# A change to a kernel

A Trainium2 kernel in Tile for eight cores. Each change is traced through the code before it is run; then its result is given, and at the end why.

## The reference

~~~python
import jax, jax.numpy as jnp
from jax import lax
import numpy as np
D_MODEL = 1024
BATCH = 1
SEQ = 2048
DEPTH = 1
CHUNK = 64
HEAD_DIM = 64
N_HEADS_SB = 4
N_HEADS_CH = 8
CONV_CH = 256
CONV_WIDTH = 3
N_PREV_CHUNKS = 8
BAND = (N_PREV_CHUNKS + 1) * CHUNK
REL_CLIP = 128
Q_BLOCK = 128
D_SB = N_HEADS_SB * HEAD_DIM
D_CH = N_HEADS_CH * HEAD_DIM
D_MIX = D_SB + D_CH + CONV_CH
D_IN = 3 * D_SB + 3 * D_CH + 3 * CONV_CH
N_OUT_GROUPS = D_MIX // HEAD_DIM
D_FF = ((8 * D_MODEL // 3 + 255) // 256) * 256
EPS = 1e-6
kernel_name = "hybrid_stickbreak_chunkattn_shortconv_block"
def rmsnorm(x, w):
    xf = x.astype(jnp.float32)
    y = xf * lax.rsqrt(jnp.mean(xf * xf, axis=-1, keepdims=True) + EPS)
    return (y * w.astype(jnp.float32)).astype(x.dtype)
def group_rmsnorm(y, w):
    b, s, _ = y.shape
    yg = y.astype(jnp.float32).reshape(b, s, N_OUT_GROUPS, HEAD_DIM)
    yg = yg * lax.rsqrt(jnp.mean(yg * yg, axis=-1, keepdims=True) + EPS)
    return (yg.reshape(b, s, D_MIX) * w.astype(jnp.float32)).astype(y.dtype)
def to_heads(t):
    b, s, _ = t.shape
    return t.reshape(b, s, -1, HEAD_DIM).transpose(0, 2, 1, 3)
def from_heads(t):
    b, h, s, d = t.shape
    return t.transpose(0, 2, 1, 3).reshape(b, s, h * d)
def stick_breaking_attention(q, k, v):
    b, h, s, d = q.shape
    n = s // Q_BLOCK
    qb = (q.astype(jnp.float32) * (d ** -0.5)).reshape(b, h, n, Q_BLOCK, d)
    kb = k.astype(jnp.float32).reshape(b, h, n, Q_BLOCK, d)
    vb = v.astype(jnp.float32).reshape(b, h, n, Q_BLOCK, d)
    idx = jnp.arange(Q_BLOCK)
    after_mat = (idx[:, None] > idx[None, :]).astype(jnp.float32)
    diag_mask = idx[None, :] < idx[:, None]
    out = jnp.zeros((b, h, n, Q_BLOCK, d), jnp.float32)
    carry = jnp.zeros((b, h, n, Q_BLOCK), jnp.float32)
    for o in range(n):
        z = jnp.einsum('bhnqd,bhnkd->bhnqk', qb[:, :, o:], kb[:, :, :n - o])
        log_rest = jax.nn.log_sigmoid(-z)
        if o == 0:
            log_rest = jnp.where(diag_mask, log_rest, 0.0)
        after = jnp.einsum('bhnqj,js->bhnqs', log_rest, after_mat) + carry[:, :, o:, :, None]
        w = jnp.exp(jax.nn.log_sigmoid(z) + after)
        if o == 0:
            w = jnp.where(diag_mask, w, 0.0)
        out = out.at[:, :, o:].add(jnp.einsum('bhnqk,bhnkd->bhnqd', w, vb[:, :, :n - o]))
        carry = carry.at[:, :, o:].add(jnp.sum(log_rest, axis=-1))
    return out.reshape(b, h, s, d).astype(v.dtype)
def chunked_relpos_attention(q, k, v, rel_bias):
    b, h, s, d = q.shape
    nc = s // CHUNK
    pad = N_PREV_CHUNKS * CHUNK
    qc = (q.astype(jnp.float32) * (d ** -0.5)).reshape(b, h, nc, CHUNK, d)
    kpad = jnp.pad(k, ((0, 0), (0, 0), (pad, 0), (0, 0))).reshape(b, h, nc + N_PREV_CHUNKS, CHUNK, d)
    vpad = jnp.pad(v, ((0, 0), (0, 0), (pad, 0), (0, 0))).reshape(b, h, nc + N_PREV_CHUNKS, CHUNK, d)
    band_idx = jnp.arange(nc)[:, None] + jnp.arange(N_PREV_CHUNKS + 1)[None, :]
    kb = kpad[:, :, band_idx].reshape(b, h, nc, BAND, d).astype(jnp.float32)
    vb = vpad[:, :, band_idx].reshape(b, h, nc, BAND, d).astype(jnp.float32)
    scores = jnp.einsum('bhcqd,bhckd->bhcqk', qc, kb)
    p = jnp.arange(CHUNK)[:, None]
    m = jnp.arange(BAND)[None, :]
    rel = jnp.clip(N_PREV_CHUNKS * CHUNK + p - m, -REL_CLIP, REL_CLIP) + REL_CLIP
    bias = rel_bias.astype(jnp.float32)[:, rel]
    valid = jnp.repeat(band_idx >= N_PREV_CHUNKS, CHUNK, axis=1)
    scores = jnp.where(valid[None, None, :, None, :], scores + bias[None, :, None], -jnp.inf)
    probs = jax.nn.softmax(scores, axis=-1)
    out = jnp.einsum('bhcqk,bhckd->bhcqd', probs, vb)
    return out.reshape(b, h, s, d).astype(v.dtype)
def short_conv_mixer(gate_b, gate_c, xc, conv_w):
    hc = gate_c * xc
    y = lax.conv_general_dilated(
        hc, conv_w[:, None, :].astype(hc.dtype), window_strides=(1,),
        padding=[(CONV_WIDTH - 1, 0)], dimension_numbers=('NWC', 'WIO', 'NWC'),
        feature_group_count=CONV_CH)
    return gate_b * y
def swiglu(x, w_gate, w_up, w_down):
    return (jax.nn.silu(x @ w_gate) * (x @ w_up)) @ w_down
def setup_float32(seed: int = 0) -> dict:
    key = jax.random.key(0)
    ks = jax.random.split(key, 14)
    f32 = jnp.float32
    def gain(k, n):
        return 1.0 + 0.02 * jax.random.normal(k, (DEPTH, n), f32)
    return {
        "x": jax.random.normal(ks[0], (BATCH, SEQ, D_MODEL), f32),
        "attn_norm_w": gain(ks[1], D_MODEL),
        "w_in": jax.random.normal(ks[2], (DEPTH, D_MODEL, D_IN), f32) * D_MODEL ** -0.5,
        "q_norm_w": gain(ks[3], HEAD_DIM),
        "k_norm_w": gain(ks[4], HEAD_DIM),
        "rel_bias": 0.1 * jax.random.normal(ks[5], (DEPTH, N_HEADS_CH, 2 * REL_CLIP + 1), f32),
        "conv_w": jax.random.normal(ks[6], (DEPTH, CONV_WIDTH, CONV_CH), f32) * CONV_WIDTH ** -0.5,
        "out_norm_w": gain(ks[7], D_MIX),
        "w_out": jax.random.normal(ks[8], (DEPTH, D_MIX, D_MODEL), f32) * D_MIX ** -0.5,
        "ffn_norm_w": gain(ks[9], D_MODEL),
        "w_gate": jax.random.normal(ks[10], (DEPTH, D_MODEL, D_FF), f32) * D_MODEL ** -0.5,
        "w_up": jax.random.normal(ks[11], (DEPTH, D_MODEL, D_FF), f32) * D_MODEL ** -0.5,
        "w_down": jax.random.normal(ks[12], (DEPTH, D_FF, D_MODEL), f32) * D_FF ** -0.5,
    }
def reference_float32(x, attn_norm_w, w_in, q_norm_w, k_norm_w, rel_bias, conv_w, out_norm_w,
              w_out, ffn_norm_w, w_gate, w_up, w_down):
    widths = [D_SB] * 3 + [D_CH] * 3 + [CONV_CH] * 3
    split_points = [int(v) for v in np.cumsum(widths)[:-1]]
    for l in range(DEPTH):
        h = rmsnorm(x, attn_norm_w[l])
        proj = h @ w_in[l]
        (q_a, k_a, v_a, q_b, k_b, v_b, g_b, g_c, x_c) = jnp.split(proj, split_points, axis=-1)
        y_sb = from_heads(stick_breaking_attention(to_heads(q_a), to_heads(k_a), to_heads(v_a)))
        qh = rmsnorm(to_heads(q_b), q_norm_w[l])
        kh = rmsnorm(to_heads(k_b), k_norm_w[l])
        y_ch = from_heads(chunked_relpos_attention(qh, kh, to_heads(v_b), rel_bias[l]))
        y_cv = short_conv_mixer(g_b, g_c, x_c, conv_w[l])
        y = group_rmsnorm(jnp.concatenate([y_sb, y_ch, y_cv], axis=-1), out_norm_w[l])
        x = x + y @ w_out[l]
        x = x + swiglu(rmsnorm(x, ffn_norm_w[l]), w_gate[l], w_up[l], w_down[l])
    return x
_drawn_inputs = setup_float32
def setup_float32(seed=0):
    import zlib
    import numpy as np
    out = dict(_drawn_inputs(seed))
    spreads = {}
    factors = {'q_norm_w': 4.525,
     'k_norm_w': 5.723,
     'out_norm_w': 3.726,
     'ffn_norm_w': 5.106,
     'rel_bias': 3.528}
    for name, (base, spread) in spreads.items():
        noise = np.random.default_rng([zlib.crc32(name.encode()), seed]).standard_normal(out[name].shape)
        drawn = base * np.exp(spread * noise) if base else spread * noise
        out[name] = __import__('jax').numpy.asarray(drawn.astype(out[name].dtype))
    for name, factor in factors.items():
        out[name] = (out[name] * factor).astype(out[name].dtype)
    return out
def setup_inputs():
    return {k: jnp.asarray(v).astype(jnp.bfloat16) for k, v in setup_float32(0).items()}
def reference(**inputs):
    out = reference_float32(**{k: v.astype(jnp.float32) for k, v in inputs.items()})
    return jax.tree.map(lambda v: v.astype(jnp.bfloat16), out)
~~~

## The kernel

This version passes the check below.

~~~python
from contextlib import ExitStack
import numpy as np
import concourse.bass as bass
import concourse.tile as tile
from concourse import mybir
from concourse.kernels.custom_comms.operand import get_peer_info
from concourse.libnrt import TRN2_NUM_CORES_PER_NODE, ArmIdentity
ARMS = [ArmIdentity(k, n=TRN2_NUM_CORES_PER_NODE) for k in range(TRN2_NUM_CORES_PER_NODE)]
AT = {a.logical: a.pa for a in ARMS}
BF = mybir.dt.bfloat16
FP = mybir.dt.float32
HF = mybir.dt.float16
AF = mybir.ActivationFunctionType
OP = mybir.AluOpType
AX = mybir.AxisListType
EPS = 1e-6
GROUPS = [list(range(8))]
NEG = -30000.0
def input_shard_spec():
    chip = ("core_a", "core_b", "hbm")
    return {"rel_bias": (None, chip, None), "x": (None, chip, None)}
def kernel(tc, ins, outs):
    nc = tc.nc
    out = outs[0]
    def dep(after, before):
        tc.add_manual_dep(
            after.ins, before.ins.name,
            mybir.DependencyInfo(mybir.DependencyClass.NoSync, mybir.DependencyReason.DATA),
            reason="order",
        )
    state = {"load": None, "phase": []}
    def act_phase(name):
        ld = nc.scalar.preload_act_table_set(name)
        for i in state["phase"]:
            dep(ld, i)
        state["load"] = ld
        state["phase"] = [ld]
    def act(*a, **k):
        i = nc.scalar.activation(*a, **k)
        dep(i, state["load"])
        state["phase"].append(i)
        return i
    with (
        tc.sbuf_pool(name="const", bufs=1) as cp,
        tc.sbuf_pool(name="wts", bufs=1) as wp,
        tc.sbuf_pool(name="act", bufs=1) as ap,
        tc.sbuf_pool(name="work", bufs=2) as kp,
        tc.tile_pool(name="dram", bufs=1, space=bass.MemoryType.DRAM) as dp,
        tc.psum_pool(name="ps", bufs=1) as pp,
        tc.manual_schedule(engines={mybir.EngineType.PE, mybir.EngineType.Activation, mybir.EngineType.DVE}),
    ):
        g = nc.gpsimd
        v = nc.vector
        mm = nc.tensor.matmul
        KQ, V0, VW = 384, 384, 132
        HAL = KQ + 2 * VW
        MSG = HAL + 4
        def et(name, dt=FP):
            return pp.tile([128, 512 if dt == FP else 1024], dt, name=name, tag="e", bufs=6)
        def ot(name):
            return pp.tile([128, 512], FP, name=name, tag="o", bufs=2)
        def rows(a):
            return a.rearrange("(r p) -> r p", p=128)
        onw = ins["out_norm_w"]
        prm0 = cp.tile([8, 128], BF, name="prm0")
        prq = cp.tile([1, 128], BF, name="prq")
        prm = cp.tile([32, 128], BF, name="prm")
        prh = cp.tile([1, 128], BF, name="prh")
        rbrow = cp.tile([1, 384], BF, name="rbrow")
        rbt = cp.tile([1, 384], BF, name="rbt")
        ident = cp.tile([128, 128], BF, name="ident")
        identh = cp.tile([128, 128], HF, name="identh")
        zer = cp.tile([128, 512], BF, name="zer")
        g.memset(ident[:], 0.0)
        g.affine_select(out=ident[:], in_=ident[:], pattern=[[-1, 128]], compare_op=OP.not_equal, fill=1.0, base=0, channel_multiplier=1)
        v.memset(zer[:], 0.0)
        v.memset(prm[:], 0.0)
        v.memset(rbt[:], 0.0)
        act_phase("natural_log_exp_and_others")
        nc.scalar.dma_start(out=prq[:, 0:64], in_=ins["q_norm_w"][0:1, :])
        nc.scalar.dma_start(out=prq[:, 64:128], in_=ins["k_norm_w"][0:1, :])
        nc.scalar.dma_start(out=rbrow[0:1, 0:257], in_=ins["rel_bias"][0, 0:1, :])
        x = ins["x"]
        xr = ap.tile([128, 2, 1024], BF, name="xr")
        for t in range(2):
            nc.sync.dma_start(out=xr[:, t, :], in_=x[0, t * 128:(t + 1) * 128, :])
        nc.sync.dma_start(out=prm0[:], in_=rows(ins["attn_norm_w"][0, :]))
        pidg = g.partition_id()
        table = np.zeros((8, 128, 16), np.float32)
        for c in range(8):
            if c < 7:
                table[c, :, 8 + c + 1] = 1.0
            table[c, :, 1] = float(c % 2)
            table[c, :, 2] = 1.0 - float(c % 2)
            table[c, :, 3] = float((c // 2) % 2)
            table[c, :, 4] = 1.0 - float((c // 2) % 2)
            for i in range(2):
                table[c, 64 + 2 * c + i, 5 + i] = -1.0
                table[c, 96 + 2 * c + i, 5 + i] = -1.0
        tab = nc.inline_tensor(table, name="core_table")
        ct = cp.tile([128, 16], FP, name="ct")
        v.tensor_copy(out=identh[:], in_=ident[:])
        g.dma_start(out=ct[:], in_=tab[bass.ds(pidg, 1), :, :].rearrange("c p n -> (c p) n"))
        w_in = ins["w_in"][0].rearrange("(k p) n -> p k n", p=128)
        wi = {}
        def w8(shape, name):
            return wp.tile(shape, BF, name=name, tag="w8", bufs=9)
        def ldw(*parts):
            t = w8([128, 8, 512], "wi")
            o = 0
            for a, n in parts:
                nc.sync.dma_start(out=t[:, :, o:o + n], in_=w_in[:, :, a:a + n])
                for q in range(0, n, 64):
                    wi[a + q] = (t, o + q)
                o += n
        def wcol(k, c0, n):
            t, o = wi[c0]
            return t[:, k, o:o + n]
        ldw((0, 512))
        ldw((768, 256), (1280, 256))
        ldw((1024, 256), (1536, 256))
        ldw((1792, 512))
        ldw((512, 256), (2304, 256))
        ldw((2560, 512))
        anti = cp.tile([128, 128], BF, name="anti")
        blk = cp.tile([128, 128], BF, name="blk")
        wm65 = cp.tile([65, 128], BF, name="wm65")
        negT = cp.tile([128, 128], HF, name="negT")
        dmask = kp.tile([128, 128], FP, name="dmask", tag="b2", bufs=4)
        farm = cp.tile([128, 64], BF, name="farm")
        fark = cp.tile([128, 64], BF, name="fark")
        cw = cp.tile([128, 144], HF, name="cw")
        H = cp.tile([128, 256], BF, name="H")
        def sel(t, base, pat, cm, cmp, fill):
            g.affine_select(out=t[:], in_=t[:], pattern=pat, compare_op=cmp, fill=fill, base=base, channel_multiplier=cm)
        g.memset(anti[:], 0.0)
        sel(anti, -127, [[1, 128]], 1, OP.not_equal, 1.0)
        g.memset(negT[:], -1.0)
        sel(negT, 0, [[-1, 128]], 1, OP.is_ge, 0.0)
        g.memset(dmask[:], 1.0)
        sel(dmask, 0, [[1, 128]], -1, OP.is_gt, 0.0)
        srcA = ap.tile([128, 8, MSG], HF, name="srcA", tag="t8a", bufs=1)
        recvA = ap.tile([128, 8, MSG], HF, name="recvA", tag="t11", bufs=1)
        qa = ap.tile([128, 2048], HF, name="qa")
        ka = ap.tile([128, 2048], HF, name="ka")
        mp = ap.tile([128, 16, 65], BF, name="mp")
        mx = cp.tile([128, 16], FP, name="mx")
        mxd = cp.tile([128, 16], FP, name="mxd")
        g.memset(mp[:], 0.0)
        g.memset(wm65[0:64, :], 1.0 / 64)
        g.memset(wm65[64:65, :], EPS)
        g.memset(farm[0:64, :], 0.0)
        g.memset(farm[64:128, :], NEG)
        g.memset(fark[0:64, :], NEG)
        g.memset(fark[64:128, :], 0.0)
        g.memset(cw[:], 0.0)
        g.memset(cw[:, 64:80], 1.0)
        g.memset(cw[:, 96:112], 1.0)
        g.memset(qa[64:128, :], 0.0)
        g.memset(ka[64:128, :], 0.0)
        g.memset(ka[64:65, :], 1.0)
        g.dma_start(out=prm[8:16, :], in_=rows(ins["ffn_norm_w"][0, :]))
        g.dma_start(out=prm[16:24, :], in_=rows(onw[0, :]))
        g.dma_start(out=prm[24:30, :], in_=ins["conv_w"][0].rearrange("w (r p) -> (w r) p", p=128))
        g.dma_start(out=prh[0:1, 0:64], in_=onw[0:1, bass.ds(pidg * 64 + 256, 64)])
        g.dma_start(out=prh[0:1, 64:128], in_=onw[0:1, bass.ds((pidg // 2) * 64, 64)])
        cols = cp.tile([128, 40], FP, name="cols")
        nw = cp.tile([128, 8], FP, name="nw")
        pw = et("pw")
        def warm(n, cnt=512):
            for _ in range(n):
                mm(pw[:, 0:cnt], lhsT=zer[:, 0:128], rhs=zer[:, 0:cnt], start=True, stop=True)
        warm(9)
        xT = ap.tile([128, 8, 256], HF, name="xT", tag="t4a", bufs=1)
        def rms_sq(src, n, d, tag):
            junk = kp.tile([128, 1024], BF, name="junk", tag="b2", bufs=4)
            st = kp.tile([128, 4], FP, name="st" + tag, bufs=4)
            h = d // 2
            v.tensor_tensor_reduce(out=junk[0:n, h:d], in0=src[:, h:d], in1=src[:, h:d], scale=1.0 / d, scalar=EPS,
                                   op0=OP.mult, op1=OP.add, accum_out=st[0:n, 3:4])
            return st, junk
        def rms_rows(src, n, d, st, junk):
            h = d // 2
            act(junk[0:n, 0:h], src[:, 0:h], AF.Square, accum_out=st[0:n, 0:1])
            act(st[0:n, 1:2], st[0:n, 0:1], AF.Ln, bias=st[0:n, 3:4], scale=1.0 / d)
            act(st[0:n, 2:3], st[0:n, 1:2], AF.Exp, scale=-0.5)
            return st[0:n, 2:3]
        def bcol(c0, n, m):
            return cols[:, c0:c0 + n].unsqueeze(2).to_broadcast([128, n, m])
        xss = []
        pt = et("pt", BF)
        nc.tensor.transpose(pt[:, 0:8], prm0[:, :], ident[0:8, 0:8])
        sqx = [rms_sq(xr[:, t, :], 128, 1024, "x") for t in range(2)]
        for t in range(2):
            r = rms_rows(xr[:, t, :], 128, 1024, *sqx[t])
            xs = kp.tile([128, 1024], HF, name="xs", tag="b2", bufs=4)
            v.tensor_scalar(out=xs[:], in0=xr[:, t, :], scalar1=r, scalar2=None, op0=OP.mult)
            xss.append(xs)
            if t == 0:
                v.tensor_copy(out=nw[:], in_=pt[:, 0:8])
        for t in range(2):
            px = et("px", HF)
            for k in range(8):
                nc.tensor.transpose(px[:, k * 128:(k + 1) * 128], xss[t][:, k * 128:(k + 1) * 128], identh[:])
            warm(3)
            nk = 5
            v.tensor_tensor(out=xT[:, 0:nk, t * 128:(t + 1) * 128], in0=px[:, 0:nk * 128].rearrange("p (k n) -> p k n", k=nk),
                            in1=nw[:, 0:nk].unsqueeze(2).to_broadcast([128, nk, 128]), op=OP.mult)
            for k in range(nk, 8):
                act(xT[:, k, t * 128:(t + 1) * 128], px[:, k * 128:(k + 1) * 128], AF.Copy, scale=nw[:, k:k + 1])
        def mm2(po_, lo, c0, c1):
            for k in range(8):
                for half_, cc_ in ((0, c0), (1, c1)):
                    mm(po_[half_ * 64:half_ * 64 + 64, lo:lo + 256], lhsT=wcol(k, cc_, 64), rhs=xT[:, k, 0:256], start=(k == 0), stop=(k == 7))
        def mm1(po_, lo, c0):
            for k in range(8):
                mm(po_[:, lo:lo + 256], lhsT=wcol(k, c0, 128), rhs=xT[:, k, 0:256], start=(k == 0), stop=(k == 7))
        v.memset(blk[:], 0.0)
        v.memset(blk[0:64, 0:64], 1.0 / 64)
        v.memset(blk[64:128, 64:128], 1.0 / 64)
        v.memset(mx[:], 3.0e38)
        v.memset(srcA[64:128, :, 256:384], 0.0)
        for t in range(2):
            v.memset(srcA[:, :, V0 + t * VW + 64:V0 + t * VW + 65], 1.0)
            v.memset(srcA[:, :, V0 + t * VW + 129:V0 + t * VW + 132], 0.0)
        sA5 = srcA[0:64].rearrange("p (i e u) c -> p i e u c", i=2, e=2)
        pk = et("pk")
        for i in range(2):
            mm1(pk, i * 256, 256 + 128 * i)
        for e in range(2):
            act(sA5[:, :, e, 0, 0:256], pk[e * 64:e * 64 + 64].rearrange("p (i c) -> p i c", i=2), AF.Copy)
        v.tensor_copy(out=sA5[:, :, :, 1, 0:256].rearrange("p i e c -> p (i e) c"), in_=sA5[:, :, :, 0, 0:256].rearrange("p i e c -> p (i e) c"))
        pq = et("pq")
        for i in range(2):
            mm1(pq, i * 256, 128 * i)
        for e in range(2):
            dst = sA5[:, :, e, :, 256:384]
            src = pq[e * 64:e * 64 + 64].rearrange("p (i u c) -> p i u c", i=2, u=2)
            if e == 0:
                v.tensor_scalar(out=dst, in0=src, scalar1=0.125, scalar2=None, op0=OP.mult)
            else:
                act(dst, src, AF.Copy, scale=0.125)
        v.tensor_copy(out=srcA[64:128, :, 0:256].rearrange("p s (i c) -> p s i c", i=2),
                      in_=ct[64:128, 5:7].unsqueeze(1).unsqueeze(3).to_broadcast([64, 8, 2, 128]))
        def exchange(recv, src, acquire=None):
            with tc.collective(replica_groups=GROUPS, shared_outs=[recv], sems=1) as cc:
                inc = cc.remote_dma_broadcast_einops(recv, src, remote_sem=cc.sems[0], rearrange="R p S c -> S p R c")
                cc.wait_inc(cc.sems[0], inc, acquire=[recv])
        exchange(recvA[:, :, 0:KQ], srcA[:, :, 0:KQ])
        srcB = ap.tile([128, 8, 256], HF, name="srcB", tag="t4b", bufs=1)
        recvB = ap.tile([128, 8, 256], HF, name="recvB")
        pend = []
        def qk_norm():
            pb_, sq_, p_ = pend.pop(0)
            pm = et("pm")
            mm(pm[:], lhsT=blk[:], rhs=sq_[:], start=True, stop=True)
            rs = kp.tile([128, 512], FP, name="rs", tag="rs", bufs=2)
            act(rs[:], pm[:], AF.Ln, bias=EPS)
            act(rs[:], rs[:], AF.Exp, scale=-0.5)
            v.scalar_tensor_tensor(out=srcB[:, p_ * 2:p_ * 2 + 2, :].rearrange("p s c -> p (s c)"), in0=pb_[:],
                                   scalar=wqk[:, 0:1], in1=rs[:], op0=OP.mult, op1=OP.mult)
        for piece in range(4):
            pb = et("pb")
            for s in range(2):
                S = piece * 2 + s
                mm2(pb, s * 256, 768 + 64 * S, 1280 + 64 * S)
            sq = kp.tile([128, 512], BF, name="sq", tag="P", bufs=5)
            act(sq[:], pb[:], AF.Square)
            if piece == 0:
                ptq = et("ptq", BF)
                nc.tensor.transpose(ptq[:, 0:1], prq[:, :], ident[0:1, 0:1])
                wqk = cp.tile([128, 1], FP, name="wqk")
                v.tensor_scalar(out=wqk[0:64, :], in0=ptq[0:64, 0:1], scalar1=0.125, scalar2=None, op0=OP.mult)
                v.tensor_copy(out=wqk[64:128, :], in_=ptq[64:128, 0:1])
            if pend:
                qk_norm()
            pend.append((pb, sq, piece))
            if piece == 1:
                rbc = cp.tile([1, 1], FP, name="rbc")
                v.tensor_copy(out=rbc[:], in_=rbrow[0:1, 256:257])
                v.tensor_scalar(out=rbt[0:1, 0:257], in0=rbrow[0:1, 0:257], scalar1=rbc[:, 0:1], scalar2=None, op0=OP.subtract)
                rbd = dp.tile([1, 384], BF, name="rbd")
                nc.sync.dma_start(out=rbd[:], in_=rbt[:])
                rbv = rbd[:]
                nc.sync.dma_start(out=H[:], in_=bass.AP(rbv.tensor, rbv.offset + 1, [[1, 128], [1, 256]]))
        vt = [srcA[:, :, V0 + t * VW:V0 + (t + 1) * VW] for t in range(2)]
        pvc = []
        for t in range(2):
            pc_ = et("pvc")
            for k in range(8):
                mm(pc_[:], lhsT=xT[:, k, t * 128:(t + 1) * 128], rhs=wcol(k, 1792, 512), start=(k == 0), stop=(k == 7))
            pvc.append(pc_)
            if t == 0:
                qk_norm()
                exchange(recvB[:], srcB[:])
                act_phase("softplus")
                Me = cp.tile([128, 128], HF, name="Me")
                Mo = cp.tile([128, 128], HF, name="Mo")
                Ne = cp.tile([128, 128], BF, name="Ne")
                No = cp.tile([128, 128], BF, name="No")
                v.tensor_scalar(out=Me[:], in0=dmask[:], scalar1=ct[:, 2:3], scalar2=ct[:, 1:2], op0=OP.mult, op1=OP.add)
                v.tensor_scalar(out=Mo[:], in0=dmask[:], scalar1=ct[:, 1:2], scalar2=None, op0=OP.mult)
                v.tensor_scalar(out=Ne[:], in0=Me[:], scalar1=1.0, scalar2=-NEG, op0=OP.subtract, op1=OP.mult)
                v.tensor_scalar(out=No[:], in0=Mo[:], scalar1=1.0, scalar2=-NEG, op0=OP.subtract, op1=OP.mult)
                MM, NM = (Me, Mo), (Ne, No)
            v.tensor_copy(out=vt[t][:, :, 0:64], in_=pc_[:].rearrange("p (s d) -> p s d", s=8))
        sbs = ExitStack()
        sbp = sbs.enter_context(tc.sbuf_pool(name="sb", bufs=1))
        pC = [ot("pC") for b in range(2)]
        for b in range(2):
            mm(pC[b][:], lhsT=zer[:, 0:128], rhs=zer[:], start=True, stop=False)
        def kA(kb):
            return recvA[:, kb // 2, (kb % 2) * 128:(kb % 2) * 128 + 128]
        def qA(lo_j, hi_j):
            return recvA[:, lo_j:hi_j, 256:384]
        sp = {}
        cpend = []
        def carry():
            kb, lo_j, hi_j = cpend.pop(0)
            b = lo_j // 4
            mm(pC[b][:, (lo_j - 4 * b) * 128:(hi_j - 4 * b) * 128], lhsT=cw[:, 16 - kb:144 - kb], rhs=sp[kb][:, (lo_j - kb // 2) * 128:(hi_j - kb // 2) * 128],
               start=False, stop=(kb == 0))
        def sb1(kb, lo_j, hi_j):
            j0 = kb // 2
            n = (hi_j - lo_j) * 128
            pz = et("pz")
            mm(pz[:, 0:n], lhsT=kA(kb), rhs=qA(lo_j, hi_j), start=True, stop=True)
            if kb not in sp:
                sp[kb] = sbp.tile([128, (8 - j0) * 128], HF, name=f"sp{kb}")
            o = (lo_j - j0) * 128
            act(sp[kb][:, o:o + n], pz[:, 0:n], AF.Softplus)
            if lo_j == j0:
                g.tensor_tensor(out=sp[kb][:, 0:128], in0=sp[kb][:, 0:128], in1=MM[kb % 2][:], op=OP.mult)
            cpend.append((kb, lo_j, hi_j))
            if len(cpend) > 4:
                carry()
        pieces = []
        for kb in range(15, -1, -1):
            j0 = kb // 2
            if j0 < 4:
                pieces += [(kb, 4, 8), (kb, j0, 4)]
            else:
                pieces += [(kb, j0, 8)]
        def sbn(n):
            for _ in range(n):
                if pieces:
                    sb1(*pieces.pop(0))
        sbn(2)
        for t in range(2):
            pvs = et("pvs")
            for k in range(8):
                mm(pvs[:, 0:256], lhsT=xT[:, k, t * 128:(t + 1) * 128], rhs=wcol(k, 512, 256), start=(k == 0), stop=(k == 7))
            v.tensor_copy(out=vt[t][:, :, 65:129].rearrange("p (h u) d -> p h u d", u=2),
                          in_=pvs[:, 0:256].rearrange("p (h d) -> p h d", h=4).unsqueeze(2).to_broadcast([128, 4, 2, 64]))
            sbn(2)
        pth = et("pth", BF)
        nc.tensor.transpose(pth[:, 0:1], prh[:, :], ident[0:1, 0:1])
        ptc = et("ptc", BF)
        nc.tensor.transpose(ptc[:, 0:32], prm[:, :], ident[0:32, 0:32])
        v.tensor_copy(out=cols[:, 0:31], in_=ptc[:, 0:31])
        v.tensor_copy(out=cols[:, 31:32], in_=pth[:, 0:1])
        v.tensor_tensor(out=cols[0:64, 32:33], in0=cols[0:64, 31:32], in1=ct[0:64, 2:3], op=OP.mult)
        v.tensor_tensor(out=cols[0:64, 33:34], in0=cols[0:64, 31:32], in1=ct[0:64, 1:2], op=OP.mult)
        v.tensor_tensor(out=cols[64:128, 34:35], in0=cols[64:128, 31:32], in1=ct[64:128, 4:5], op=OP.mult)
        v.tensor_tensor(out=cols[64:128, 35:36], in0=cols[64:128, 31:32], in1=ct[64:128, 3:4], op=OP.mult)
        yc = ap.tile([128, 2, 256], BF, name="yc")
        sqc = kp.tile([128, 512], BF, name="sqc", tag="sqc", bufs=1)
        ycf = kp.tile([128, 512], FP, name="ycf", tag="ycf", bufs=1)
        hcs = {}
        def conv1(c):
            pg, px_ = et("pg"), et("pxc")
            for p_, c0 in ((pg, 2560), (px_, 2816)):
                for k in range(8):
                    mm(p_[:, 0:256], lhsT=wcol(k, c0 + c * 128, 128), rhs=xT[:, k, :], start=(k == 0), stop=(k == 7))
            gc = kp.tile([128, 256], FP, name="gc", tag="b2", bufs=4)
            act(gc[:], pg[:, 0:256], AF.Copy)
            hc = kp.tile([128, 258], FP, name="hc", tag="hc", bufs=2)
            v.tensor_tensor(out=hc[:, 2:258], in0=px_[:, 0:256], in1=gc[:], op=OP.mult)
            v.tensor_tensor(out=srcA[:, :, HAL + 2 * c:HAL + 2 * c + 2], in0=hc[:, 256:258].unsqueeze(1).to_broadcast([128, 8, 2]),
                            in1=ct[:, 8:16].unsqueeze(2).to_broadcast([128, 8, 2]), op=OP.mult)
            hcs[c] = hc
        def conv2(c):
            hc = hcs[c]
            pgb = et("pgb")
            for k in range(8):
                mm(pgb[:, 0:256], lhsT=wcol(k, 2304 + c * 128, 128), rhs=xT[:, k, :], start=(k == 0), stop=(k == 7))
            v.tensor_reduce(out=hc[:, 0:2], in_=recvA[:, :, HAL + 2 * c:HAL + 2 * c + 2].rearrange("p r c -> p c r"), axis=AX.X, op=OP.add)
            cv = kp.tile([128, 256], FP, name="cv", tag="cv", bufs=1)
            v.tensor_scalar(out=cv[:], in0=hc[:, 0:256], scalar1=cols[:, 24 + c:25 + c], scalar2=None, op0=OP.mult)
            v.scalar_tensor_tensor(out=cv[:], in0=hc[:, 1:257], scalar=cols[:, 26 + c:27 + c], in1=cv[:], op0=OP.mult, op1=OP.add)
            v.scalar_tensor_tensor(out=cv[:], in0=hc[:, 2:258], scalar=cols[:, 28 + c:29 + c], in1=cv[:], op0=OP.mult, op1=OP.add)
            hcs[c] = cv
            v.tensor_tensor(out=ycf[:, c * 256:(c + 1) * 256], in0=pgb[:, 0:256], in1=hcs[c][:], op=OP.mult)
            act(sqc[:, c * 256:(c + 1) * 256], ycf[:, c * 256:(c + 1) * 256], AF.Square)
        mrow = []
        dg = {}
        def rowneg():
            q0 = mrow.pop(0)
            pr = et("pr")
            for i in range(4):
                mm(pr[0:65, i * 128:(i + 1) * 128], lhsT=mp[:, q0 + i, :], rhs=ident[:], start=True, stop=True)
            v.tensor_copy(out=qa[64:65, q0 * 128:q0 * 128 + 512], in_=pr[64:65, :])
        def ch1(t):
            if t % 4 == 0:
                dg["d"] = et("pD")
            pD = dg["d"]
            d0 = (t % 4) * 128
            lo = max(0, t - 4)
            off = 4 - (t - lo)
            qt = qa[:, t * 128:(t + 1) * 128]
            if t > 0:
                pS = et("pS")
                mm(pS[:, off * 128:512], lhsT=qt, rhs=ka[:, lo * 128:t * 128], start=True, stop=False)
                if t >= 4:
                    mm(pS[:, 0:64], lhsT=ident[:], rhs=farm[:], start=False, stop=False)
                mm(pS[:, 384:512], lhsT=H[:, 128:256], rhs=anti[:], start=False, stop=True)
            mm(pD[:, d0:d0 + 128], lhsT=qt, rhs=ka[:, t * 128:(t + 1) * 128], start=True, stop=False)
            mm(pD[:, d0:d0 + 128], lhsT=H[:, 0:128], rhs=anti[:], start=False, stop=True)
            if t > 0:
                v.tensor_reduce(out=mx[:, t:t + 1], in_=pS[:, off * 128:512], axis=AX.X, op=OP.max, negate=True)
            if t % 4 == 3:
                q0 = t - 3
                v.tensor_reduce(out=mxd[:, q0:q0 + 4], in_=pD[:].rearrange("p (i c) -> p i c", i=4), axis=AX.X, op=OP.max, negate=True)
                v.tensor_tensor(out=mp[:, q0:q0 + 4, 64:65], in0=mx[:, q0:q0 + 4].unsqueeze(2), in1=mxd[:, q0:q0 + 4].unsqueeze(2), op=OP.min)
                mrow.append(q0)
            elif t % 4 == 1 and mrow:
                rowneg()
        v.memset(H[0:64, 0:64], NEG)
        v.tensor_copy(out=qa[0:64, :], in_=recvB[0:64, :, :].rearrange("p r c -> p (r c)"))
        v.tensor_copy(out=ka[0:64, :], in_=recvB[64:128, :, :].rearrange("p r c -> p (r c)"))
        conv1(0)
        sbn(1)
        conv1(1)
        exchange(recvA[:, :, V0:MSG], srcA[:, :, V0:MSG])
        sbn(1)
        extra = {5: lambda: conv2(0), 7: lambda: conv2(1)}
        for t in range(11):
            ch1(t)
            sbn(2)
            if t in extra:
                extra[t]()
        sbn(24)
        while cpend:
            carry()
        act_phase("natural_log_exp_and_others")
        wo = wp.tile([128, 8, 1024], BF, name="wo")
        g.tensor_copy(out=wo[:, :, 0:1], in_=recvB[:, :, 0:1])
        nc.sync.dma_start(out=wo[:], in_=ins["w_out"][0].rearrange("(r p) n -> p r n", p=128))
        wgv = ins["w_gate"][0].rearrange("(k p) n -> p k n", p=128)
        wuv = ins["w_up"][0].rearrange("(k p) n -> p k n", p=128)
        fw = []
        for f2 in range(11):
            t = w8([128, 8, 2, 256], "fw")
            if f2 < 9:
                g.tensor_copy(out=t[:, 0, :, 0:1], in_=recvB[:, 0:2, 0:1])
            nc.sync.dma_start(out=t[:, :, 0, :], in_=wgv[:, :, f2 * 256:(f2 + 1) * 256])
            nc.sync.dma_start(out=t[:, :, 1, :], in_=wuv[:, :, f2 * 256:(f2 + 1) * 256])
            fw.append(t)
        wdv = ins["w_down"][0].rearrange("(k p) n -> p k n", p=128)
        wd = []
        for a in range(0, 22, 4):
            n = min(4, 22 - a)
            t = w8([128, 4, 1024], "wd")
            nc.sync.dma_start(out=t[:, 0:n, :], in_=wdv[:, a:a + n, :])
            wd.append(t)
        def split(b):
            js = slice(b * 4, b * 4 + 4)
            tmp = kp.tile([128, 512], HF, name="ctmp", tag="P", bufs=5)
            act(tmp[96:112, :], pC[b][96:112, :], AF.Copy)
            v.tensor_copy(out=recvA[64:80, js, 256:384], in_=pC[b][64:80, :].rearrange("p (j c) -> p j c", j=4))
            v.tensor_tensor(out=recvA[96:112, js, 256:384], in0=pC[b][96:112, :].rearrange("p (j c) -> p j c", j=4),
                            in1=tmp[96:112, :].rearrange("p (j c) -> p j c", j=4), op=OP.subtract)
        srcC = ap.tile([128, 8, 256], BF, name="srcC", tag="t4a", bufs=1)
        recvC = ap.tile([128, 8, 256], BF, name="recvC")
        recvS = ap.tile([128, 8, 128], BF, name="recvS")
        srcS = ap.tile([128, 8, 128], BF, name="srcS")
        po = {}
        so = {}
        def chunk_item(gi, n_, kb, last):
            q0 = gi * 4
            t0, t1 = max(kb, q0), min(kb + 4, q0 + 3)
            n = (t1 - t0 + 1) * 128
            c0 = (t0 - q0) * 128
            def front():
                pT = et("pT")
                lst = [(0, n, ka[:, kb * 128:(kb + 1) * 128], qa[:, t0 * 128:t0 * 128 + n])]
                b1 = min(kb + 1, t1)
                if b1 >= t0:
                    nb = (b1 - t0 + 1) * 128
                    h0 = (t0 - kb) * 128
                    lst.append((0, nb, anti[:], H[:, h0:h0 + nb]))
                if kb + 4 <= t1:
                    f0 = (kb + 4 - t0) * 128 + 64
                    lst.append((f0, f0 + 64, ident[:], fark[:]))
                for i, (lo, hi, l, r) in enumerate(lst):
                    mm(pT[:, lo:hi], lhsT=l, rhs=r, start=(i == 0), stop=(i == len(lst) - 1))
                P = kp.tile([128, 512], HF, name="P", tag="P", bufs=5)
                act(P[:, 0:n], pT[:, 0:n], AF.Exp)
                return P
            def back(P):
                if n_ == 0:
                    po[gi] = et("po")
                mm(po[gi][0:65, c0:c0 + n], lhsT=recvA[:, kb // 2, V0 + (kb % 2) * VW:V0 + (kb % 2) * VW + 65], rhs=P[:, 0:n], start=(n_ == 0), stop=last)
                if last:
                    sqo = kp.tile([65, 512], BF, name="sqo", tag="sqo", bufs=2)
                    act(sqo[:], po[gi][0:65, :], AF.Square)
                    later.append([2, lambda: chunk_norm(gi, sqo)])
            return front, back
        def chunk_norm(gi, sqo):
            pmo = et("pmo")
            mm(pmo[:], lhsT=wm65[:], rhs=sqo[:], start=True, stop=True)
            rso = kp.tile([128, 512], FP, name="rso", tag="rs", bufs=2)
            act(rso[0:64, :], pmo[0:64, :], AF.Ln)
            act(rso[0:64, :], rso[0:64, :], AF.Exp, scale=-0.5)
            for e in range(2):
                v.scalar_tensor_tensor(out=srcC[e * 64:e * 64 + 64, gi * 2:gi * 2 + 2, :].rearrange("p s c -> p (s c)"), in0=po[gi][0:64, :],
                                       scalar=cols[0:64, 32 + e:33 + e], in1=rso[0:64, :], op0=OP.mult, op1=OP.mult)
            if gi == 3:
                exchange(recvC[:], srcC[:])
        def sb_item(kb, lo_j, hi_j):
            j0 = kb // 2
            ja = max(j0, lo_j)
            n = (hi_j - ja) * 128
            def front():
                pE = et("pE")
                mm(pE[:, 0:n], lhsT=kA(kb), rhs=qA(ja, hi_j), start=True, stop=False)
                if ja == j0:
                    mm(pE[:, 0:128], lhsT=ident[:], rhs=NM[kb % 2][:], start=False, stop=False)
                mm(pE[:, 0:n], lhsT=negT[:], rhs=sp[kb][:, (ja - j0) * 128:(hi_j - j0) * 128], start=False, stop=True)
                W = kp.tile([128, 512], HF, name="W", tag="P", bufs=5)
                act(W[:, 0:n], pE[:, 0:n], AF.Exp)
                return W
            def back(W):
                b = lo_j // 4
                if kb == 2 * hi_j - 1:
                    so[b] = ot("oS")
                    mm(so[b][:], lhsT=zer[:, 0:128], rhs=zer[:], start=True, stop=False)
                vb = V0 + (kb % 2) * VW + 1
                mm(so[b][:, (ja - lo_j) * 128:(hi_j - lo_j) * 128], lhsT=recvA[:, kb // 2, vb:vb + 128], rhs=W[:, 0:n], start=False, stop=(kb == 0))
                if kb == 0:
                    sqs = kp.tile([128, 512], BF, name="sqs", tag="sqo", bufs=2)
                    act(sqs[:], so[b][:], AF.Square)
                    later.append([2, lambda: sb_norm(b, sqs)])
            return front, back
        def sb_norm(b, sqs):
            pms = et("pms")
            mm(pms[:], lhsT=blk[:], rhs=sqs[:], start=True, stop=True)
            rss = kp.tile([128, 512], FP, name="rss", tag="rs", bufs=2)
            act(rss[64:128, :], pms[64:128, :], AF.Ln, bias=EPS)
            act(rss[64:128, :], rss[64:128, :], AF.Exp, scale=-0.5)
            for e in range(2):
                v.scalar_tensor_tensor(out=srcS[e * 64:e * 64 + 64, b * 4:b * 4 + 4].rearrange("p s c -> p (s c)"), in0=so[b][64:128, :],
                                       scalar=cols[64:128, 34 + e:35 + e], in1=rss[64:128, :], op0=OP.mult, op1=OP.mult)
        def conv_norm():
            pmc = et("pmc")
            mm(pmc[:], lhsT=blk[:], rhs=sqc[:], start=True, stop=True)
            rsc = kp.tile([128, 512], FP, name="rsc", tag="rs", bufs=2)
            act(rsc[:], pmc[:], AF.Ln, bias=EPS)
            act(rsc[:], rsc[:], AF.Exp, scale=-0.5)
            for c in range(2):
                v.scalar_tensor_tensor(out=yc[:, c, :], in0=ycf[:, c * 256:(c + 1) * 256], scalar=cols[:, 22 + c:23 + c],
                                       in1=rsc[:, c * 256:(c + 1) * 256], op0=OP.mult, op1=OP.mult)
        ci, s1, s0 = [], [], []
        for gi in range(4):
            q0 = gi * 4
            kbs = [q0] + [kb for kb in range(max(0, q0 - 4), q0 + 4) if kb != q0]
            for n_, kb in enumerate(kbs):
                ci.append(chunk_item(gi, n_, kb, n_ == len(kbs) - 1))
        for kb in range(15, -1, -1):
            s1.append(sb_item(kb, 4, 8))
        for kb in range(7, -1, -1):
            s0.append(sb_item(kb, 0, 4))
        items = ci[:12]
        for a, b in zip(ci[12:], s1):
            items += [a, b]
        items += s0
        later = [[1, lambda: ch1(11)], [2, lambda: ch1(12)], [3, lambda: split(1)], [4, lambda: ch1(13)], [5, lambda: split(0)],
                 [6, lambda: ch1(14)], [7, lambda: ch1(15)], [9, rowneg], [11, conv_norm]]
        live = []
        while mrow:
            rowneg()
        def step():
            for l in later:
                l[0] -= 1
            while later and later[0][0] <= 0:
                later.pop(0)[1]()
        for f, b in items:
            live.append((b, f()))
            if len(live) > 2:
                bb, w = live.pop(0)
                bb(w)
                step()
        for bb, w in live:
            bb(w)
        yC = ap.tile([128, 4, 256], BF, name="yC")
        rC = recvC[:].rearrange("p (i e) c -> p i e c", e=2)
        v.tensor_tensor(out=yC[:], in0=rC[:, :, 0, :], in1=rC[:, :, 1, :], op=OP.add)
        py = {}
        for t in range(2):
            tok = slice(t * 128, (t + 1) * 128)
            for b in range(2):
                py[t, b] = et("py")
            passes = [(yc[:, c, tok], wo[:, 6 + c, :]) for c in range(2)]
            passes += [(ident[:], xr[:, t, :])]
            passes += [(yC[:, i, tok], wo[:, 2 + i, :]) for i in range(4)]
            for i, (l, w) in enumerate(passes):
                for b in range(2):
                    mm(py[t, b][:], lhsT=l, rhs=w[:, b * 512:(b + 1) * 512], start=(i == 0), stop=False)
                if t == 0 and i == 2:
                    while later:
                        later.pop(0)[1]()
        exchange(recvS[:], srcS[:])
        yS = ap.tile([128, 2, 256], BF, name="yS")
        rS = recvS[:].rearrange("p (i e t) c -> p i e t c", i=2, e=2)
        v.tensor_tensor(out=yS[:].rearrange("p i (t c) -> p i t c", t=2), in0=rS[:, :, 0, :, :], in1=rS[:, :, 1, :, :], op=OP.add)
        sbs.close()
        ffs = ExitStack()
        fp = ffs.enter_context(tc.sbuf_pool(name="ffn", bufs=2, reuse_waits="tile"))
        x1 = ap.tile([128, 2, 1024], FP, name="x1", tag="t8a", bufs=1)
        hT = ap.tile([128, 2, 8, 128], BF, name="hT", tag="t4b", bufs=1)
        sts, hss = [], []
        pw = ot("pw2")
        def fnorm(t):
            st = sts[t]
            v.tensor_tensor(out=st[:, 2:3], in0=st[:, 0:1], in1=st[:, 1:2], op=OP.add)
            act(st[:, 2:3], st[:, 2:3], AF.Ln, bias=EPS, scale=1.0 / 1024)
            act(st[:, 3:4], st[:, 2:3], AF.Exp, scale=-0.5)
            hs = kp.tile([128, 1024], BF, name="hs", tag="b2", bufs=4)
            v.tensor_scalar(out=hs[:, 0:512], in0=py[t, 0][:], scalar1=st[:, 3:4], scalar2=None, op0=OP.mult)
            if t == 0:
                v.tensor_scalar(out=hs[:, 512:1024], in0=py[t, 1][:], scalar1=st[:, 3:4], scalar2=None, op0=OP.mult)
            else:
                act(hs[:, 512:1024], py[t, 1][:], AF.Copy, scale=st[:, 3:4])
            hss.append(hs)
        def ftrans(t):
            for b in range(2):
                phx = et("phx", BF)
                for k in range(4):
                    nc.tensor.transpose(phx[:, k * 128:(k + 1) * 128], hss[t][:, b * 512 + k * 128:b * 512 + (k + 1) * 128], ident[:])
                v.tensor_tensor(out=hT[:, t, b * 4:b * 4 + 4, :], in0=phx[:, 0:512].rearrange("p (k n) -> p k n", k=4),
                                in1=bcol(8 + b * 4, 4, 128), op=OP.mult)
        for t in range(2):
            tok = slice(t * 128, (t + 1) * 128)
            st = kp.tile([128, 4], FP, name="stf", bufs=2)
            sts.append(st)
            for b in range(2):
                for i in range(2):
                    mm(py[t, b][:], lhsT=yS[:, i, tok], rhs=wo[:, i, b * 512:(b + 1) * 512], start=False, stop=(i == 1))
                junk = kp.tile([128, 512], BF, name="junkf", tag="P", bufs=5)
                act(junk[:], py[t, b][:], AF.Square, accum_out=st[:, b:b + 1])
            if t == 0:
                fnorm(0)
        warm(5)
        ftrans(0)
        fnorm(1)
        warm(2)
        act_phase("silu_and_others")
        aT = ap.tile([128, 22, 256], BF, name="aT", tag="t11", bufs=1)
        pfs = {}
        NS = 2
        def gate_up(f, t=None):
            if f not in pfs:
                pfs[f] = ot("pf") if f < NS else et("pf")
            pf = pfs[f]
            for j in range(2):
                for k in range(8):
                    w = fw[f // 2][:, k, j, (f % 2) * 128:(f % 2) * 128 + 128]
                    if t is None:
                        mm(pf[:, j * 256:(j + 1) * 256], lhsT=w, rhs=hT[:, :, k, :], start=(k == 0), stop=(k == 7))
                    else:
                        mm(pf[:, j * 256 + t * 128:j * 256 + (t + 1) * 128], lhsT=w, rhs=hT[:, t, k, :], start=(k == 0), stop=(k == 7))
        def swish(f):
            sg = kp.tile([128, 256], FP, name="sg", tag="rs", bufs=2)
            act(sg[:], pfs[f][:, 0:256], AF.Silu)
            v.tensor_tensor(out=aT[:, f, :], in0=pfs[f][:, 256:512], in1=sg[:], op=OP.mult)
        NS = 2
        for f in range(NS):
            gate_up(f, 0)
        ftrans(1)
        for t in range(2):
            for b in range(2):
                v.tensor_copy(out=x1[:, t, b * 512:(b + 1) * 512], in_=py[t, b][:])
        for f in range(NS):
            gate_up(f, 1)
            swish(f)
        for f in range(NS, 22):
            gate_up(f)
            swish(f)
        ov = out[0].rearrange("(r t p) n -> t p r n", r=8, t=2)
        pieces = [(0, 0, 512), (0, 512, 512), (1, 0, 512), (1, 512, 384), (1, 896, 128)]
        evs = [w8([128, 8, n], "ev") for t, c, n in pieces[:3]]
        ev3 = fp.tile([128, 8, 384], BF, name="ev3", bufs=1)
        ev4 = fp.tile([128, 8, 128], BF, name="ev4", bufs=1)
        evs += [ev3, ev4]
        yos = []
        for t, c, n in pieces:
            pd = et("pd")
            for f in range(22):
                mm(pd[:, 0:n], lhsT=aT[:, f, t * 128:(t + 1) * 128], rhs=wd[f // 4][:, f % 4, c:c + n], start=(f == 0), stop=(f == 21))
            yo = kp.tile([128, n], BF, name="yo%d" % c, tag="P", bufs=5)
            v.tensor_tensor(out=yo[:], in0=pd[:, 0:n], in1=x1[:, t, c:c + n], op=OP.add)
            yos.append(yo)
        with tc.collective(replica_groups=GROUPS, shared_outs=[e[:] for e in evs], sems=5) as cc:
            for arm in tc.SwitchCoreId([mybir.EngineType.Pool, mybir.EngineType.SP], n=TRN2_NUM_CORES_PER_NODE):
                rank = arm.logical % 8
                base = arm.logical - rank
                if rank:
                    to = get_peer_info(arm.pa, AT[base])
                    for i, yo in enumerate(yos):
                        cc.remote_dma(evs[i][:, rank, :], yo[:], remote_sem=cc.sems[i], pid=to.peer_pid,
                                      routing_id=to.peer_routing_id, dma_engine_mask=to.peer_dma_mask)
                else:
                    cc.wait_entry_barrier(synchronizes=[e[:] for e in evs])
                    inc = sum(get_peer_info(AT[base + r], arm.pa).peer_dma_mask.bit_count() for r in range(1, 8))
                    for i, (t, c, n) in enumerate(pieces):
                        cc.wait_inc(cc.sems[i], inc, acquire=[evs[i][:]])
                        nc.sync.dma_start(out=ov[t, :, 0:1, c:c + n], in_=yos[i][:].unsqueeze(1))
                        nc.sync.dma_start(out=ov[t, :, 1:8, c:c + n], in_=evs[i][:, 1:8, :])
        ffs.close()
~~~

## The check

Each version is built for the chip and then run in the instruction-level simulator with its race detector on. The run must end, and the outputs must be finite and agree with the reference within bounds. A version can fail by a data race, a semaphore race, a deadlock, NaN or inf, wrong values, a read of memory that it has not written, or a refusal by the build. The simulator fills memory that was never written with NaN and refuses most reads of bytes that still belong to an earlier tile. Tile gives a tile its slot at its first write; tiles of one tag take their slots in the order in which the code first writes them, while other ready work may be reordered; a deadlock over slots is found when the kernel is built. The race detector takes semaphore waits and drains, with what follows from them, as order. Queue order serves between TensorE's matmuls and transposes, except in the row-tile case below; on another engine it does not order a compute instruction's write after an earlier compute instruction's read, whatever the distance. It also counts as data races, when nothing orders them, two engines on one PSUM bank and 32-partition quadrant, reads included; two matmuls from different row tiles of one tiling mode into one bank and quadrant; and two Pool instructions in which different Q7 cores both read or both write the same 16 partitions, the cores being counted from each operand's start partition. A wait on an engine's compute instruction covers its earlier compute instructions. Most reads of SBUF or PSUM bytes last written under another tensor's name are refused, padding included.

## Change 1, to the kernel above

~~~diff
--- before.py
+++ after.py
@@ -399,7 +399,7 @@
             pr = et("pr")
             for i in range(4):
                 mm(pr[0:65, i * 128:(i + 1) * 128], lhsT=mp[:, q0 + i, :], rhs=ident[:], start=True, stop=True)
-            v.tensor_copy(out=qa[64:65, q0 * 128:q0 * 128 + 512], in_=pr[64:65, :])
+            act(qa[64:65, q0 * 128:q0 * 128 + 512], pr[64:65, :], AF.Copy)
         def ch1(t):
             if t % 4 == 0:
                 dg["d"] = et("pD")
@@ -433,10 +433,10 @@
         conv1(1)
         exchange(recvA[:, :, V0:MSG], srcA[:, :, V0:MSG])
         sbn(1)
-        extra = {5: lambda: conv2(0), 7: lambda: conv2(1)}
-        for t in range(11):
+        extra = {5: lambda: conv2(0), 6: lambda: conv2(1)}
+        for t in range(8):
             ch1(t)
-            sbn(2)
+            sbn(3)
             if t in extra:
                 extra[t]()
         sbn(24)
@@ -467,7 +467,7 @@
             js = slice(b * 4, b * 4 + 4)
             tmp = kp.tile([128, 512], HF, name="ctmp", tag="P", bufs=5)
             act(tmp[96:112, :], pC[b][96:112, :], AF.Copy)
-            v.tensor_copy(out=recvA[64:80, js, 256:384], in_=pC[b][64:80, :].rearrange("p (j c) -> p j c", j=4))
+            act(recvA[64:80, js, 256:384], pC[b][64:80, :].rearrange("p (j c) -> p j c", j=4), AF.Copy)
             v.tensor_tensor(out=recvA[96:112, js, 256:384], in0=pC[b][96:112, :].rearrange("p (j c) -> p j c", j=4),
                             in1=tmp[96:112, :].rearrange("p (j c) -> p j c", j=4), op=OP.subtract)
         srcC = ap.tile([128, 8, 256], BF, name="srcC", tag="t4a", bufs=1)
@@ -570,20 +570,26 @@
             s1.append(sb_item(kb, 4, 8))
         for kb in range(7, -1, -1):
             s0.append(sb_item(kb, 0, 4))
-        items = ci[:12]
-        for a, b in zip(ci[12:], s1):
-            items += [a, b]
-        items += s0
-        later = [[1, lambda: ch1(11)], [2, lambda: ch1(12)], [3, lambda: split(1)], [4, lambda: ch1(13)], [5, lambda: split(0)],
-                 [6, lambda: ch1(14)], [7, lambda: ch1(15)], [9, rowneg], [11, conv_norm]]
+        items = ci[:4]
+        ci = ci[4:]
+        while ci:
+            items.append(ci.pop(0))
+            if s1:
+                items.append(s1.pop(0))
+        items += s1 + s0
+        later = [[0, lambda: split(1)], [2, lambda: ch1(8)], [4, lambda: ch1(9)], [5, lambda: split(0)], [6, lambda: ch1(10)],
+                 [8, lambda: ch1(11)], [10, rowneg], [12, lambda: ch1(12)], [14, lambda: ch1(13)],
+                 [16, lambda: ch1(14)], [18, lambda: ch1(15)], [20, rowneg], [24, conv_norm]]
         live = []
         while mrow:
             rowneg()
         def step():
             for l in later:
                 l[0] -= 1
-            while later and later[0][0] <= 0:
-                later.pop(0)[1]()
+            due = [l for l in later if l[0] <= 0]
+            for l in due:
+                later.remove(l)
+                l[1]()
         for f, b in items:
             live.append((b, f()))
             if len(live) > 2:
~~~

### Trace

1. Hunks in order.
   - `rowneg`: the copy of `pr[64:65, :]` (PSUM tag "e") into `qa[64:65, ...]` moves from VectorE to ScalarE.
   - The loop over `ch1` runs `range(8)` instead of 11, with `sbn(3)` for `sbn(2)`, and `conv2(1)` moves from t=7 to t=6.
   - `split`: the copy of `pC[b][64:80]` into `recvA[64:80, js, 256:384]` moves to ScalarE.
   - The item list has 4 chunk items first, then chunk and stick items alternate. The `later` counters are new, and `ch1(8)` to `ch1(10)` join that list. `step` runs every due entry instead of only a due head.

2. Are the two new ScalarE operands legal? The source is fp32 PSUM, the destination fp16 SBUF, and the start partition is 64 on both sides, with 1 and 16 partitions. The Trainium skill's PSUM page lets ScalarE read PSUM, and the write goes to SBUF, so the 4-byte PSUM write rule is not involved. The 3-D form has the shape [16, 4, 128] on both sides. The value is the same fp32 rounded to fp16.

3. Does the activation table matter? `rowneg` at t=5 runs while "softplus" is loaded; the others run under "natural_log_exp_and_others". The Trainium skill's ScalarE page says that copy sits in every set as filler. `act` ties each one to its load through `dep(i, state["load"])`.

4. Does the new engine leave a bank conflict? In `split`, ScalarE reads pC rows 96:112, then rows 64:80, and VectorE reads rows 96:112 for the subtraction. That subtraction also needs `tmp`, which ScalarE writes from the same rows, so Tile places a wait. The remaining pair is quadrant 2 against quadrant 3, and Tile also orders same-bank accesses of two engines. In `rowneg` the four matmuls into `pr` precede the one read, through a tracked dependency.

5. Stick pieces: kb 15..8 give 8 and kb 7..0 give 16, so 24. Before the loop 2 + 2 + 2 + 1 + 1 = 8 are taken. Trips t=0..4 take 15, and t=5 takes the last one. `sbn(24)` then finds none, and `while cpend: carry()` still closes both pC groups with kb == 0 before any `split`.

6. Loop over `ch1`: t=0 opens pD, t=3 appends q0=0 to `mrow`, and t=5 calls `rowneg` for 0. t=7 appends 4 and closes the second pD. `while mrow: rowneg()` handles 4 before the items. No pD stays open across the boundary, and `ch1(8)` opens a fresh one because 8 % 4 == 0. `conv2(1)` at t=6 still follows `conv1(1)` and the exchange of `recvA[:, :, V0:MSG]`; `cv` with one buffer was last read by `conv2(0)` at t=5.

7. Item positions: groups have 4, 8, 8, 8 chunk items, 28 in all, with 16 in s1 and 8 in s0. Indices 0..3 hold group 0. Pairs fill indices 4..35: chunk items ci[4+k] at 4+2k, s1[k] at 5+2k. Indices 36..43 are ci[20..27], and 44..51 are s0. The first step comes after front(2), so step m follows front(m+1).

8. Is every carry in place before its stick item reads it? `split(1)` starts at 0 and runs at step 1, after front(2). The first s1 front is index 5 and reads `qA(7, 8)`. s1 with kb < 8 uses `ja = max(j0, lo_j)`, at least 4, so it never reads j < 4. `split(0)` runs at step 5, after front(6), while s0 starts at 44. Chunk items read recvA only from column V0=384, so `split` does not disturb them.

9. Is `qa` row 64 zero during scoring and filled before the chunk fronts? `ch1(8..11)` run at steps 2, 4, 6, 8; `ch1(9)` finds `mrow` empty. `rowneg` at step 10 (after front 11) takes 8, and group 2 starts at index 20. `ch1(12..15)` run at steps 12, 14, 16, 18; `ch1(13)` finds `mrow` empty because step 10 popped it. `rowneg` at step 20 (after front 21) takes 12; group 3 starts at 36. Each group is scored before its own row is written, and groups 0 and 1 are done before the loop.

10. New `step`: `due` is a copy, so removal while running is safe. `remove` compares counter and function; the two `rowneg` entries hold different counters, so the right entry goes. `chunk_norm` entries appended in `back` are decremented by the following step and run one step after it.

11. Are later results traced before their readers? Chunk item 43 is backed after front(45), so `chunk_norm(3)` with `exchange(recvC[:], srcC[:])` runs after front(46), before `yC` reads recvC. conv_norm runs at step 24, before `yc` is read. s1's last item, index 35, is backed after front(37), and `sb_norm(1)` follows after front(38). s0's last item is 51, backed in the tail loop; `sb_norm(0)` is then flushed at `t == 0 and i == 2`, ahead of `exchange(recvS[:], srcS[:])`.

12. Could slots deadlock? Tag "o" has two: pC[0] and pC[1]. `so[1]` is first written in back(5), after front(7), when both `split` calls (steps 1 and 5) are already issued. `so[0]` is written in back(44) with pC[0] long read; `pw2` follows `sb_norm(1)`. Tag "e" has 6: tiles held across later code are one po (two from back(4) to group 0's norm at step 5) and one pD, plus a pS, pr or pmo in use. po[1] ends in its norm after front(21), and po[2] first appears in back(20) after front(22). Each pT or pE is released by the Exp issued right after it. While the items run, at most four are needed at once.

13. Tag "P" has 5: two live weights remain during a step, plus `ctmp`. "sqo" with 2: each square is consumed one step after it is queued; squares come from backs 3, 18, 34, 35, 43 and 51. Backs 34 and 35 fall at adjacent steps and hold two tiles, which just fits; their norms then run before back 43. "rs" tiles are consumed inside their norms.

14. Cross-engine order: PE, ScalarE and VectorE keep the written order, and every dependency examined points to an earlier line. `pr` now waits for VectorE's `mp`, and ScalarE for `pr`, with no return edge. No wait was removed by hand; Tile derives the waits for the new readers and writers, including ScalarE's write of `qa` after PE's reads in `ch1`.

15. No fault was found. The riskiest new access is the s1 front at index 5, reading carry rows that `split(1)` must already have written; `[0, lambda: split(1)]`, run at step 1, closes it. The two adjacent "sqo" tiles are the next tightest place, and two buffers cover them. The forecast is a pass.

Verdict before the run: it passes the check (chance of passing: 88 in 100).

### Result

The version passed the check.

## Why change 1 passed

A near version produced NaN or inf:

~~~text
concourse.bass_interp.WorkerFailure: Worker process crashed during simulation: 3 (exit code 1), 4 (exit code 1), 5 (exit code 1), 6 (exit code 1), 7 (exit code 1), 8 (exit code 1)
Worker 3 raised bass_rust.NonfiniteError: dt.float32@pT_937_set:[[512, 128], [1, 512]]_acted has 10 nonfinite elements, 0.0152587890625%
(The other workers' errors are in this exception's `raised`, and on stderr.)
~~~

From that version to this one:

~~~diff
--- before.py
+++ after.py
@@ -435,5 +435,5 @@
         sbn(1)
         extra = {5: lambda: conv2(0), 6: lambda: conv2(1)}
-        for t in range(7):
+        for t in range(8):
             ch1(t)
             sbn(3)
@@ -578,7 +578,7 @@
                 items.append(s1.pop(0))
         items += s1 + s0
-        later = [[0, lambda: split(1)], [1, lambda: ch1(7)], [2, lambda: ch1(8)], [3, lambda: split(0)], [4, lambda: ch1(9)], [5, lambda: ch1(10)],
-                 [6, lambda: ch1(11)], [7, rowneg], [8, lambda: ch1(12)], [10, lambda: ch1(13)],
-                 [12, lambda: ch1(14)], [14, lambda: ch1(15)], [17, rowneg], [22, conv_norm]]
+        later = [[0, lambda: split(1)], [2, lambda: ch1(8)], [4, lambda: ch1(9)], [5, lambda: split(0)], [6, lambda: ch1(10)],
+                 [8, lambda: ch1(11)], [10, rowneg], [12, lambda: ch1(12)], [14, lambda: ch1(13)],
+                 [16, lambda: ch1(14)], [18, lambda: ch1(15)], [20, rowneg], [24, conv_norm]]
         live = []
         while mrow:
~~~

The weakest place is the running-max row of chunk group 1. A chunk item's `front` computes Exp of a score without any other subtraction, so `qa[64:65, ...]` must already hold the negated maximum from `rowneg`.

Here `for t in range(8)` includes `ch1(7)`, the trip with `t % 4 == 3` that appends 4 to `mrow`. `while mrow: rowneg()` then writes that row before any item. Group 1's first item sits at index 4, right after the four in `items = ci[:4]`.

The near version stopped at `range(7)` and put `[1, lambda: ch1(7)]` in `later`, so `mrow` was empty at the `while`. Step m follows front(m+1), so 4 was appended after front(2). Its `rowneg` came only inside `ch1(9)`, due at step 4, after front(5). Front(4) had by then read the zero row set by `g.memset(qa[64:128, :], 0.0)`, and Exp of raw scores overflowed. The message names `pT...acted` with 10 nonfinite elements. It does not give the item, but by this count index 4 is the only chunk front traced ahead of its group's max row.

Groups 2 and 3 stay safe: `rowneg` runs after front(11) and front(21), ahead of indices 20 and 36. The rule is Tile's: it orders a read against writes already traced, so a row written later in the code does not protect an earlier read.

On a chip. No chip run of this version is shown, and a pass in the simulator leaves that open.

The trace in hindsight. Steps 6 and 9 decided it: `while mrow: rowneg()` handles 4 before the items, and the later rows precede indices 20 and 36. Step 7's layout recounts correctly: 28 chunk items, 16 in s1 and 8 in s0 make 52, with group 1 from index 4. Step 15 named the carry rows read at index 5 as the riskiest access. That access is sound, but the near run shows that the max row read at index 4 was the one that broke, and steps 6 and 9 had already closed it. The pass settles the check's view of slots on "o", "e", "P" and "sqo" in steps 12 and 13, and of the banks in step 4.

To carry over. When score passes are moved into a deferred list among the items, number each step against the fronts and check that each group's max row is written before that group's first Exp, including rows written as a side effect of another deferred call.
